# A change to a kernel

A Trainium2 kernel in raw Bass. Each change is traced through the code before it is run; then its result is given, and at the end why.

## The inputs

From the reference program:

~~~python
D_MODEL = 1024
BATCH = 1
SEQ = 512
DEPTH = 2
D_FF = 4 * D_MODEL
NORM_EPS = 1e-6
N_EVEN = (DEPTH + 1) // 2
N_ODD = DEPTH // 2
GDN_HEADS = 8
GDN_HEAD_DIM = 64
GDN_WIDTH = GDN_HEADS * GDN_HEAD_DIM
GDN_CONV = 4
GDN_CHUNK = 64
SC_WIDTH = D_MODEL - GDN_WIDTH
SC_CONV = 3
EVEN_IN = 4 * GDN_WIDTH + 2 * GDN_HEADS + 3 * SC_WIDTH
NSA_HEADS = 16
NSA_HEAD_DIM = D_MODEL // NSA_HEADS
NSA_KV_GROUPS = 4
NSA_HPG = NSA_HEADS // NSA_KV_GROUPS
NSA_KV_WIDTH = NSA_KV_GROUPS * NSA_HEAD_DIM
CMP_BLOCK = 32
CMP_STRIDE = 16
CMP_HIDDEN = 256
SEL_BLOCK = 64
N_SELECT = 16
WINDOW = 512
Q_BLOCK = 128
ODD_IN = NSA_HEADS * NSA_HEAD_DIM + 6 * NSA_KV_WIDTH + 3 * NSA_HEADS
ROPE_THETA = 500000.0
ROPE_DIM = NSA_HEAD_DIM // 4
N_HEADS = D_MODEL // 128
QK_NOPE_DIM = 64
QK_ROPE_DIM = 32
QK_HEAD_DIM = QK_NOPE_DIM + QK_ROPE_DIM
V_HEAD_DIM = 64
ATTN_WIDTH = N_HEADS * V_HEAD_DIM
Q_LORA_RANK = D_MODEL // 4
KV_LORA_RANK = D_MODEL // 4
ROPE_THETA_2 = 10000.0
N_BRANCHES = 2
def setup_inputs(seed=0):
    out = dict(first_inputs(seed))
    for name, value in second_inputs(seed + 1).items():
        if name != "x":
            out[name + "_2"] = value
    return out
def setup_inputs(seed=0):
    import zlib
    import numpy as np
    out = dict(_drawn_inputs(seed))
    spreads = {}
    factors = {'mix_norm': 4.146,
     'mlp_norm': 5.125,
     'final_norm': 5.281,
     'ev_o_norm': 8.0,
     'od_cmp_pos': 3.553,
     'norm_g_2': 4.035,
     'q_latent_g_2': 8.0,
     'kv_latent_g_2': 8.0,
     'w_uq_2': 3.502,
     'q_head_g_2': 8.0,
     'k_head_g_2': 8.0,
     'b_merge_2': 7.545}
    for name, (base, spread) in spreads.items():
        noise = np.random.default_rng([zlib.crc32(name.encode()), seed]).standard_normal(out[name].shape)
        drawn = base * np.exp(spread * noise) if base else spread * noise
        out[name] = jnp.asarray(drawn.astype(out[name].dtype))
    for name, factor in factors.items():
        out[name] = (out[name] * factor).astype(out[name].dtype)
    return out
~~~

## The kernel

This version passes the check below. Parts that the changes do not touch are left out, as marked.

~~~python
import numpy as np
from concourse import mybir
F32 = mybir.dt.float32
F32R = mybir.dt.float32r
BF16 = mybir.dt.bfloat16
ACT = mybir.ActivationFunctionType
ALU = mybir.AluOpType
AX = mybir.AxisListType.X
P = 128
T = 512
D = 1024
KT = D // P
NT = T // P
FF_PARTS = 4
RING = 3
TILES = 8
GEMM_BANKS = 4
EPS = 1e-6
GDN_H, GDN_D = 8, 64
NSA_H, NSA_D, NSA_G = 16, 64, 4
N_CMP = T // 16
KC_ROW = (T + 16) // 2
MLA_H, MLA_QK, MLA_NOPE, MLA_ROPE = 8, 96, 64, 32
FG = 4
ROPE_SWAP = np.roll(np.arange(MLA_ROPE), MLA_ROPE // 2)
LAYERS2 = 2
NEG = -1e30
NSA_HEADS = [4 * (2 * (j // 4) + s) + j % 4 for j in range(8) for s in range(2)]
def columns(widths):
    at, out = 0, {}
    for name, width in widths:
        out[name] = (at, width)
        at += width
    return out, at
COMMON, COMMON_N = columns([("ident", P), ("ones", P)])
# ... lines 36 to 38 left out
PHASE_N = max(PHASE0_N, PHASE1_N, PHASE2_N)
PARAMS, PARAMS_N = columns([
# ... lines 41 to 87 left out
    def pad(w, cols):
        return np.pad(w, ((0, 0), (0, cols - w.shape[1])))
    def add(tiles):
        tiles = list(tiles)
        assert len(tiles) % TILES == 0
        for n in range(0, len(tiles), TILES):
            blocks.append(np.concatenate(tiles[n:n + TILES], 1))
    def out_major(w):
        return [w[k:k + P, m:m + P] for m in range(0, w.shape[1], P) for k in range(0, w.shape[0], P)]
    def in_major(w):
        return [w[k:k + P, m:m + P] for k in range(0, w.shape[0], P) for m in range(0, w.shape[1], P)]
    def mlp(layer):
        up, down = inp["w_up"][layer], inp["w_down"][layer]
        for q in range(FF_PARTS):
            add(out_major(up[:, q * D:(q + 1) * D]))
            add(out_major(down[q * D:(q + 1) * D]))
# ... lines 104 to 150 left out
def parameter_array(inp):
    out = np.zeros((P, PARAMS_N), np.float32)
    def put(name, a, n=0):
        at = PARAMS[name][0] + n
        out[:a.shape[0], at:at + a.shape[1]] = a
    def tiles(v):
        return v.reshape(-1, P).T
# ... lines 158 to 164 left out
    put("o_norm", np.tile(inp["ev_o_norm"][0], 2)[:, None])
# ... lines 166 to 168 left out
    for k in range(2):
        put("cmp_k_w2", np.tile(inp["od_cmp_k_w2"][0][k * P:(k + 1) * P], (1, 2)), k * P)
# ... lines 171 to 173 left out
        put("q_latent", tiles(inp["q_latent_g_2"][l]), l * 2)
        put("kv_latent", tiles(inp["kv_latent_g_2"][l]), l * 2)
        for name in ("q_head", "k_head"):
            gain = inp[name + "_g_2"][l]
            put(name, np.concatenate([gain, gain[MLA_NOPE + ROPE_SWAP]])[:, None], l)
        for branch in range(2):
            put("merge", tiles(inp["b_merge_2"][l, branch]), (l * 2 + branch) * KT)
    return out
L2_ORDER = [4, 5, 6, 7, 0, 1, 2, 3]
BESIDE = {2: [("gT",)], 3: [("gc",)], 4: [("gl",)], 5: [("gcr",)], **{6 + p: [("bb", p)] for p in range(4)}, 10: []}
for n, i in enumerate(L2_ORDER):
    BESIDE[3 + n] = BESIDE[3 + n] + [("l2", i)]
NORMS = [0, 1, 2, 3, "final", 4, 5]
def plan_core():
    block, bank, split = {}, {}, {}
    uses, fills, turn, at = [0] * 8, [0] * 8, [0, 0], 0
    def use(key, pool):
        b = pool * GEMM_BANKS + turn[pool] % 4
        turn[pool] += 1
        take(key, b, pool == 1 and key[0] not in ("l2", "on", "lat", "hs2"))
    def take(key, b, announced=True):
        bank[key] = (b, uses[b], fills[b])
        uses[b] += 1
        fills[b] += announced
    def gemm(keys, blocks):
        nonlocal at
        for key in keys:
            block[key] = (at, at + blocks - 1)
            use(key, 0)
        at += blocks
    def scratch(*key):
        use(key, 1)
    def splits(*keys):
        for key in keys:
            split[key] = len(split)
    def norm(n):
        scratch("ssq", n)
        if n != "final":
            splits(*[("h", n, k) for k in range(KT)])
    def each(name, *rest, n):
        for m in range(n):
            gemm([(name, *rest, m)], 1)
    def mlp(layer):
        norm(2 * layer + 1)
        for q in range(FF_PARTS):
            each("up", layer, q, n=KT)
            splits(*[("a", layer, q, m) for m in range(KT)])
            each("down", layer, q, n=KT)
# ... lines 222 to 224 left out
    each("z", n=4)
    for i in range(4):
        for name in ("cg", "hs", "bg"):
            gemm([(name, i)], 1)
        splits(("yb", i))
    for t in range(12):
        for key in BESIDE.get(t, ()):
            scratch(*key)
    for c in range(NT):
        scratch("kt", c)
        scratch("vt", c)
    for p in range(4):
        for name in ("gcb", "kk", "qk"):
            for s in range(2):
                scratch(name, 2 * p + s)
        for level in range(7):
            for name in (("y", "dx") if level else ("xt",)):
                for s in range(2):
                    scratch(name, 2 * p + s, level)
        for s in range(2):
            scratch("u", 2 * p + s)
            scratch("w", 2 * p + s)
    for p in range(4):
        scratch("eg", p)
    for c in range(NT):
        if c:
            scratch("ws", c, 0)
# ... lines 252 to 300 left out
        for which in range(2):
# ... lines 302 to 307 left out
        for which in range(2):
# ... lines 309 to 332 left out
def halves(a, level, odd):
    return a.rearrange("p (g two e) -> p two g e", two=2, e=2 ** level)[:, odd]
def grouped(a, level):
    return a.rearrange("p (g e) -> p g e", e=2 ** level)
class Core:
    pass
def place(nc, c):
    at = (nc.sbuf_base + 63) // 64 * 64
    top = nc.sbuf_usable_end
    def put(name, shape, offset, dtype=F32):
        size = (4 * int(np.prod(shape[1:])) + 31) // 32 * 32
        assert offset + size <= top, (name, offset + size - top)
        return nc.alloc_sbuf_tensor_at(name, shape, dtype, offset=offset), offset + size
# ... lines 346 to 374 left out
    c.qkv, o = put("qkv", [P, 12, T], local)
    c.u, _ = put("u", [P, NT, T], local + 8 * 2048)
    c.z, o = put("z", [P, 4, T], o)
    c.egc, _ = put("egc", [P, 4, T], o)
    c.kb, o = put("kb", [P, 4, T], o)
    c.sc, _ = put("sc", [P, 3, T], o)
    c.wT, o = put("wT", [P, 4, T], o)
    c.X, _ = put("X", [P, 2, T], o)
    c.g_row, o = put("g_row", [P, T], o)
    c.e_row, o = put("e_row", [P, T], o)
    c.beta_row, o = put("beta_row", [P, T], o)
    c.gc_row, o = put("gc_row", [P, T], o)
    c.tok, o = put("tok", [P, 8, 32], o)
    c.S, o = put("S", [P, 4, GDN_D], o)
    c.notyet16, o = put("notyet16", [P, P], o, BF16)
    c.eye16, o = put("eye16", [P, P], o, BF16)
    assert o <= tail, o - tail
    c.kd, o = put("kd", [P, NT, T], h)
    c.gdn_o, _ = put("gdn_o", [P, 4, T], o)
    c.kbe, o = put("kbe", [P, NT, T], o)
    c.vb, o = put("vb", [P, NT, T], o)
    c.vnew, _ = put("vnew", [P, T], o)
    c.MT, o = put("MT", [P, 2, T], o)
    c.ML, o = put("ML", [P, 2, T], o)
    assert o == a
    c.AT0, _ = put("AT0", [P, 4, T], a)
    c.AT1, _ = put("AT1", [P, 4, T], a + 16384)
    c.q, o = put("q", [P, 8, T], local)
    c.ks, o = put("ks", [P, 2, T], o)
    c.kw, o = put("kw", [P, 2, T], o)
    c.v, o = put("v", [P, NT, T], o)
    c.gate_row, o = put("gate_row", [P, T], o)
    c.gate, o = put("gate", [P, NT, 48], o)
    c.kcb, o = put("kcb", [P, P], o)
    c.vcb, o = put("vcb", [P, 4, NSA_D], o)
# ... lines 410 to 447 left out
def add_semaphores(nc, ctx, c):
    def sem(name):
        return ctx.enter_context(nc.semaphore(name))
# ... lines 451 to 466 left out
    c.vector_step = sem("vector_step")
# ... lines 468 to 490 left out
    c.ml_ready = sem("ml_ready")
    c.xt_ready = sem("xt_ready")
# ... lines 493 to 512 left out
def program_tensor(pe, nc, c, block, bank, split):
    mm = nc.tensor.matmul
    ident, ones = c.common[:, 0:P], c.common[:, P:2 * P]
    sums = [0]
    def claim(key):
        b, n, _ = bank[key]
        if n:
            pe.wait_ge(c.bank_read[b], n)
        return c.psum[b]
    def fill(key):
        return c.bank_filled[bank[key][0]]
    def read(key):
        b, n, _ = bank[key]
        pe.wait_ge(c.bank_read[b], n + 1)
    def three(out, w_hi, w_lo, x_hi, x_lo, first, last):
        mm(out, w_hi, x_lo, start=first, stop=False)
        mm(out, w_lo, x_hi, start=False, stop=False)
        return mm(out, w_hi, x_hi, start=False, stop=last)
    def gemm(key, x_hi, x_lo, tile0=0, needs=None, cols=T, view=None):
# ... lines 532 to 546 left out
        outs = [claim(key) for key in keys]
# ... lines 548 to 561 left out
    def sum_squares(key, over, n=1, rows=P):
        out = claim(key)
        for k in range(n):
            i = sums[0]
            pe.wait_ge(c.sq_ready, i + 1)
            mm(out[0:rows, :], over, c.sq[0:rows, i % 2, :], start=k == 0, stop=k == n - 1).then_inc(c.sq_used, 1)
            sums[0] += 1
    def norm_sum(n):
        i = NORMS.index(n)
        out = claim(("ssq", n))
        pe.wait_ge(c.norm_sum, (i + 1) * (KT - 1))
        mm(out[:, :], ones, c.norm[:, i % 2, :], start=True, stop=True).then_inc(fill(("ssq", n)), 1)
    def tiles(t, n=KT, first=0):
        return [t[:, first + k, :] for k in range(n)]
    def parted(*key, first=0):
        return lambda k: pe.wait_ge(c.split_lo, split[(*key, first + k)] + 1)
    h_hi, h_lo = tiles(c.h_hi), tiles(c.h_lo)
    a_hi, a_lo = tiles(c.a_hi), tiles(c.a_lo)
    def mlp(layer):
        n = 2 * layer + 1
        for q in range(FF_PARTS):
            for m in range(KT):
                gemm(("up", layer, q, m), h_hi, h_lo, needs=parted("h", n) if q == m == 0 else None)
                if q == m == 0:
                    norm_sum(n)
            for m in range(KT):
                gemm(("down", layer, q, m), a_hi, a_lo, needs=parted("a", layer, q) if m == 0 else None)
# ... lines 589 to 597 left out
    for t in range(12):
        gemm((("cg", "hs", "bg")[t % 3], t // 3), h_hi, h_lo)
        for key in BESIDE.get(t, ()):
# ... lines 601 to 619 left out
            else:
                p = key[1]
                ins = mm(out[:, :], k0["pair_row"][0:8, p * P:p * P + P], c.beta_row[0:8, :], start=True, stop=True)
            ins.then_inc(fill(key), 1)
    pe.wait_ge(c.l2_ready, 8)
    for ch in range(NT):
        for name, first in (("kt", 4), ("vt", 8)):
            out = claim((name, ch))
            if name == "vt" and ch == 0:
                pe.wait_ge(c.silu_done, 12)
            for p in range(4):
                ins = nc.tensor.transpose(out[:, p * P:p * P + P], c.qkv[:, first + p, ch * P:ch * P + P], ident)
            ins.then_inc(fill((name, ch)), 1)
    read(("gcr",))
    for p in range(4):
        read(("bb", p))
    pe.wait_ge(c.notyet16_ready, 1)
    chunks = [slice(ch * P, ch * P + P) for ch in range(NT)]
    for p in range(4):
        for s in range(2):
            h = 2 * p + s
            out = claim(("gcb", h))
            mm(out[:, :], ident[0:8, h:h + 1].to_broadcast([8, P]), c.gc_row[0:8, :], start=True, stop=False)
            mm(out[:, :].rearrange("p (n i) -> p n i", n=NT), c.eye16[:, :], c.notyet16[:, :].unsqueeze(1).to_broadcast([P, NT, P]),
               start=False, stop=True).then_inc(fill(("gcb", h)), 1)
        for name in ("kk", "qk"):
            outs = [claim((name, 2 * p + s)) for s in range(2)]
            for t in chunks:
                for s in range(2):
                    r = slice(64 * s, 64 * s + 64)
                    right = c.kb[r, p, t] if name == "kk" else c.qkv[r, p, t]
                    ins = mm(outs[s][:, t], c.qkv[r, 4 + p, t], right, start=True, stop=True)
                    if t is chunks[-1]:
                        ins.then_inc(fill((name, 2 * p + s)), 1)
        for s in range(2):
            h = 2 * p + s
            out = claim(("xt", h, 0))
            pe.wait_ge(c.xt_ready, h + 1)
            for t in chunks:
                ins = nc.tensor.transpose(out[:, t], c.XT[:, s, t], ident)
            ins.then_inc(fill(("xt", h, 0)), 1)
        for level in range(1, 6):
            for s in range(2):
                h, n = 2 * p + s, (5 * p + level - 1) * 2 + s
                out = claim(("y", h, level))
                pe.wait_ge(c.ml_ready, n + 1)
                read(("dx", h, level - 1) if level > 1 else ("xt", h, 0))
                for t in chunks:
                    ins = mm(out[:, t], c.ML[:, s, t], c.X[:, s, t], start=True, stop=True)
                ins.then_inc(fill(("y", h, level)), 1)
            for s in range(2):
                h = 2 * p + s
                out = claim(("dx", h, level))
                read(("y", h, level))
                for ch, t in enumerate(chunks):
                    u = slice(ch * 64, ch * 64 + 64)
                    mm(grouped(out[:, u], level), c.XT[:, s, t], halves(c.Y[:, s, t], level, 0), start=True, stop=True)
                    v = slice(256 + ch * 64, 256 + ch * 64 + 64)
                    ins = mm(grouped(out[:, v], level), c.Y[:, s, t], halves(c.XT[:, s, t], level, 1), start=True, stop=True)
                ins.then_inc(fill(("dx", h, level)), 1)
        low, high = slice(0, 64), slice(64, P)
        for s in range(2):
            out = claim(("y", 2 * p + s, 6))
            read(("dx", 2 * p + s, 5))
            for ch in range(NT):
                ins = mm(out[high, ch * 64:ch * 64 + 64], c.MT[low, s, ch * P + 64:ch * P + P], c.X[low, s, ch * P:ch * P + 64],
                         start=True, stop=True)
            ins.then_inc(fill(("y", 2 * p + s, 6)), 1)
        for s in range(2):
            out = claim(("dx", 2 * p + s, 6))
            read(("y", 2 * p + s, 6))
            for ch in range(NT):
                ins = mm(out[low, ch * 64:ch * 64 + 64], c.Y[high, s, ch * 64:ch * 64 + 64], c.XT[high, s, ch * P + 64:ch * P + P],
                         start=True, stop=True)
            ins.then_inc(fill(("dx", 2 * p + s, 6)), 1)
        for s in range(2):
            h = 2 * p + s
            out = claim(("u", h))
# ... lines 698 to 701 left out
            for ch, t in enumerate(chunks):
                ins = mm(out[:, ch * 64:ch * 64 + 64], c.XT[:, s, t], c.vb[:, ch, h * 64:h * 64 + 64], start=True, stop=True)
            ins.then_inc(fill(("u", h)), 1)
            out = claim(("w", h))
            for ch, t in enumerate(chunks):
                ins = mm(out[64 * s:64 * s + 64, t], c.kbe[:, ch, h * 64:h * 64 + 64], c.XT[:, s, t], start=True, stop=True)
            ins.then_inc(fill(("w", h)), 1)
    for p in range(4):
        out = claim(("eg", p))
        mm(out[:, :], k0["pair_row"][0:8, p * P:p * P + P], c.gc_row[0:8, :], start=True, stop=True)\
            .then_inc(fill(("eg", p)), 1)
    for h in range(GDN_H):
        read(("w", h))
    pe.wait_ge(c.qe_ready, 4)
    for ch, t in enumerate(chunks):
        if ch:
            read(("ds", ch - 1))
            for s in range(2):
                out, r = claim(("ws", ch, s)), slice(64 * s, 64 * s + 64)
                for p in range(4):
                    ins = mm(out[:, p * 64:p * 64 + 64], c.wT[r, p, t], c.S[r, p, :], start=True, stop=True)
                ins.then_inc(fill(("ws", ch, s)), 1)
        out = claim(("o", ch))
        if ch:
# ... lines 726 to 728 left out
        for h in range(GDN_H):
# ... lines 730 to 733 left out
            ins = mm(o, c.vnew[:, h * 64:h * 64 + 64], (c.AT0, c.AT1)[h // 4][:, h % 4, t], start=ch == 0, stop=True)
        ins.then_inc(fill(("o", ch)), 1)
        out = claim(("ds", ch))
        for h in range(GDN_H):
            r, p = slice(64 * (h % 2), 64 * (h % 2) + 64), h // 2
            ins = mm(out[r, p * 64:p * 64 + 64], c.kd[:, ch, h * 64:h * 64 + 64], c.vnew[:, h * 64:h * 64 + 64],
                     start=True, stop=True)
        ins.then_inc(fill(("ds", ch)), 1)
        for m in (2 * ch, 2 * ch + 1):
            gemm(("outb", m), a_hi[4:8], a_lo[4:8], tile0=4 * (m % 2), needs=parted("yb") if m == 0 else None)
# ... lines 744 to 755 left out
    for tt in range(NT):
        ins = mm(out[:, tt:tt + 1], c.norm[0:1, NORMS.index(2) % 2, tt * P:tt * P + P], ones[0:1, 0:1], start=True, stop=True)
    ins.then_inc(fill(("rcol",)), 1)
    token_major([("v", tt) for tt in range(NT)], c.h_hi, c.h_lo, KT)
    for kv in range(2):
# ... lines 761 to 767 left out
    for tt in range(NT):
        ins = nc.tensor.transpose(out[:, 48 * tt:48 * tt + 48], c.gate_row[0:48, tt * P:tt * P + P], ident[0:48, 0:48])
    ins.then_inc(fill(("gateT",)), 1)
    pa = {n: c.params[:, a:a + w] for n, (a, w) in PARAMS.items()}
    out = claim(("kcb",))
    read(("cmp1", 0, 0))
    read(("cmp1", 0, 1))
    for k in range(2):
        ins = mm(out[:, 0:P], pa["cmp_k_w2"][:, k * P:k * P + P], c.hid_k[:, k, :], start=k == 0, stop=k == 1)
    ins.then_inc(fill(("kcb",)), 1)
    out = claim(("vcb",))
    read(("cmp1", 1, 0))
# ... lines 780 to 914 left out
        outs = [claim(("f", l, g)) for g in range(FG)]
# ... lines 916 to 936 left out
def x_final(eng, c, bank, n, k):
    if n == 0:
        eng.wait_ge(c.x_loaded[k // 2], 16)
        return
    if n == 4:
        eng.wait_ge(c.final_ready, k + 1)
        return
    key = {1: ("out", 0, k), 2: ("down", 0, FF_PARTS - 1, k), 3: ("out", 1, k), "final": ("down", 1, FF_PARTS - 1, k),
           5: ("out2", 0, k)}[n]
    b, use, _ = bank[key]
    eng.wait_ge(c.bank_read[b], use + 1)
def source_numbers(split):
    return {key: n for n, key in enumerate(k for k in split if k[0] in ("h", "ya", "cn", "m"))}
def program_scalar(act, nc, c, block, bank, split, n_blocks):
# ... lines 951 to 956 left out
    def weights(upto):
        while count["w"] <= min(upto, n_blocks - 1):
            b = count["w"]
            act.wait_ge(c.raw_loaded[b % RING], 16 * (b // RING + 1))
            if b >= RING:
                act.wait_ge(c.block_used, b - RING + 1)
            f(c.w_hi[:, b % RING, :], c.raw[:, b % RING, :], ACT.Copy).then_inc(c.w_hi_ready, 1)
            count["w"] += 1
    def product(key):
        weights(block[key][1] + 2)
        act.wait_ge(c.block_used, block[key][1] + 1)
        return c.psum[bank[key][0]]
    def filled(key):
        b, _, n = bank[key]
        act.wait_ge(c.bank_filled[b], n + 1)
        return c.psum[b]
    def read(key):
        b, n, _ = bank[key]
        act.wait_ge(c.bank_read[b], n + 1)
    def release(key):
        return c.bank_read[bank[key][0]]
    def step(ins):
        ins.then_inc(c.scalar_step, 1)
        count["step"] += 1
        act.wait_ge(c.scalar_step, count["step"])
    def square_buffer(i, sem, value):
        if reader[i % 2]:
            act.wait_ge(*reader[i % 2])
        reader[i % 2] = (sem, value)
        return c.sq[:, i % 2, :]
    def square(src, rows=P):
        i = count["sq"]
        f(square_buffer(i, c.sq_used, i + 1)[0:rows, :], src, ACT.Square).then_inc(c.sq_ready, 1)
        count["sq"] += 1
    def log_mean(dst, key, width, n=1, rows=P):
        count["used"] += n
        act.wait_ge(c.sq_used, count["used"])
        f(dst, c.psum[bank[key][0]][0:rows, :], ACT.Ln, bias=eps[0:rows, :], scale=1.0 / width).then_inc(release(key), 1)
    def rstds(keys, width, n=1):
        outs = [c.rstd[:, (count["rstd"] + i) % 2, :] for i in range(len(keys))]
        for key, out in zip(keys, outs):
            log_mean(out, key, width, n)
        for key, out in zip(keys, outs):
            read(key)
            f(out, out, ACT.Exp, scale=-0.5).then_inc(c.rstd_ready, 1)
        count["rstd"] += len(keys)
    def hi(key, dst, after=None):
        if after:
            read(after)
        elif key in source:
            act.wait_ge(c.split_src, source[key] + 1)
        f(dst, c.stage[:, split[key] % 3, :], ACT.Copy).then_inc(c.split_hi, 1)
    def norm_tile(n, k, split_too=True):
        slot = NORMS.index(n) % 2
# ... lines 1011 to 1013 left out
        else:
            i = count["norm_sq"]
            dst = square_buffer(i, c.norm_sum, i + 1)
            count["norm_sq"] += 1
        f(dst, c.x[:, k, :], ACT.Square).then_inc(c.norm_sq, 1)
        if split_too:
            h = 4 if n == "final" else n
            hi(("h", h, k), c.h_hi[:, k, :])
    def norm_root(n):
        out = c.norm[:, NORMS.index(n) % 2, :]
        f(out, filled(("ssq", n))[:, :], ACT.Ln, bias=eps, scale=1.0 / D).then_inc(release(("ssq", n)), 1)
        read(("ssq", n))
        f(out, out, ACT.Exp, scale=-0.5).then_inc(c.norm_ready, 1)
    def products_before_norm(n, *key):
        for m in range(KT):
            passed(*key, m)
            if m:
                norm_tile(n, m - 1)
        norm_tile(n, KT - 1)
    def passed(*key):
        weights(block[key][1] + 2)
# ... lines 1035 to 1060 left out
    for i in range(12):
        passed("qkv", i)
        act.wait_ge(c.conv_ready, i + 1)
        f(c.qkv[:, i, :], c.qkv[:, i, :], ACT.Silu).then_inc(c.silu_done, 1)
    for i in range(4):
        passed("z", i)
# ... lines 1067 to 1069 left out
    step(f(c.e_row[0:8, :], c.e_row[0:8, :], ACT.Exp, scale=-1.0))
    f(c.tiny[0:8, 0:1], pa["a_log"][0:8, :], ACT.Exp).then_inc(c.a_exp_ready, 1)
    f(c.e_row[0:8, :], c.e_row[0:8, :], ACT.Ln, bias=c.common[0:8, P:P + 1]).then_inc(c.g_ln_ready, 1)
    for t in range(12):
        passed(("cg", "hs", "bg")[t % 3], t // 3)
        if t and t % 3 == 0:
            hi(("yb", t // 3 - 1), c.a_hi[:, 3 + t // 3, :], after=("bg", t // 3 - 1))
        n = t - 3
        if 0 <= n + 1 < 8:
            square(c.qkv[:, L2_ORDER[n + 1], :])
        if 0 <= n < 8:
            if n >= 2:
                act.wait_ge(c.l2_ready, n - 1)
            rstds([("l2", L2_ORDER[n])], 1.0)
    hi(("yb", 3), c.a_hi[:, 7, :], after=("bg", 3))
    act.wait_ge(c.ekd_in, 1)
    f(c.tok[:, 3, :], c.tok[:, 7, :], ACT.Exp).then_inc(c.ekd_ready, 1)
    f(c.tok[:, 4, :], c.tok[:, 2, :], ACT.Exp).then_inc(c.egt_ready, 1)
    for p in range(4):
        for s in range(2):
            h = 2 * p + s
            out = filled(("gcb", h))
            for ch in range(NT):
                t = slice(ch * P, ch * P + P)
                ins = f(c.ML[:, s, t], out[:, t], ACT.Exp, bias=c.tok[:, 6, 8 * ch + h:8 * ch + h + 1])
            ins.then_inc(release(("gcb", h)), 1)
        for level in range(7):
            for s in range(2):
                key, dst = (("y", 2 * p + s, level), c.Y) if level else (("xt", 2 * p + s, 0), c.X)
                part = (slice(64, P), slice(0, NT * 64)) if level == 6 else (slice(0, P), slice(0, T))
                f(dst[:, s, :][part], filled(key)[part], ACT.Copy).then_inc(release(key), 1)
        for s in range(2):
            key, r = ("w", 2 * p + s), slice(64 * s, 64 * s + 64)
            f(c.wT[r, p, :], filled(key)[r, :], ACT.Copy).then_inc(release(key), 1)
    for p in range(4):
        f(c.egc[:, p, :], filled(("eg", p))[:, :], ACT.Exp).then_inc(release(("eg", p)), 1)
    for m in range(KT):
        passed("outb", m)
    read(("o", NT - 1))
    first = source[("ya", 0)]
    square(c.gdn_o[:, 0, :])
    square(c.gdn_o[:, 1, :])
    rstds([("on", 0), ("on", 1)], GDN_D)
    square(c.gdn_o[:, 2, :])
# ... lines 1114 to 1140 left out
    for kv in range(2):
        for m in range(2):
# ... lines 1143 to 1146 left out
            if kv:
                dst = c.hid_v[:, m, :].rearrange("p (g n c) -> p g n c", g=4, n=4)
                src = src.rearrange("p (g c) -> p g c", g=4).unsqueeze(2).to_broadcast([P, 4, 4, N_CMP])
            f(dst, src, ACT.Silu, bias=c.tiny[:, 8 + i:9 + i]).then_inc(release(key), 1)
    f(c.kcb[:, :], filled(("kcb",))[:, 0:P], ACT.Copy).then_inc(release(("kcb",)), 1)
    f(c.vcb[:, :, :].rearrange("p g d -> p (g d)"), filled(("vcb",))[:, 0:4 * NSA_D], ACT.Copy).then_inc(release(("vcb",)), 1)
    for qt in range(NT + 1):
        if qt < NT:
            act.wait_ge(c.cmp_shift, qt + 1)
            f(c.cmp_e[:, qt % 2, :], c.cmp_s[:, qt % 2, :], ACT.Exp).then_inc(c.cmp_exp, 1)
        if qt:
            key = ("pcT", qt - 1)
# ... lines 1159 to 1161 left out
    for i in range(len(items) + 2):
# ... lines 1163 to 1169 left out
        if 1 <= i <= len(items):
            j, s, qt = items[i - 1]
            for br in range(2):
                n, key, end = 2 * (i - 1) + br, ("t1", j, s, qt, br), (qt + 1) * P
                f(c.probT[:, n % 4, 0:end], filled(key)[:, 0:end], ACT.Copy).then_inc(release(key), 1)
        if i >= 2 and items[i - 2][1:] == (1, NT - 1):
            j = items[i - 2][0]
# ... lines 1177 to 1195 left out
        for which, name in enumerate(("cq", "ckv")):
# ... lines 1197 to 1211 left out
        def square_head(batch, i):
            h = 4 * (batch % 2) + i
            if batch < 2:
                read(("uq", l, h))
            else:
                read(("kn", l, h // 2))
                act.wait_ge(c.kpe_ready, l + 1)
            square((c.q2, c.k2)[batch // 2][0:MLA_QK, h, :], MLA_QK)
# ... lines 1220 to 1277 left out
def program_vector(dve, nc, c, block, bank, split):
    v = nc.vector
    tt_op, stt = v.tensor_tensor, v.scalar_tensor_tensor
    source = source_numbers(split)
    pa = {n: c.params[:, a:a + w] for n, (a, w) in PARAMS.items()}
    ident = c.common[:, 0:P]
    count = {"step": 0, "rstd": 0, "norm_sq": 0, "norm_sum": 0}
    def product(key):
        dve.wait_ge(c.block_used, block[key][1] + 1)
        return c.psum[bank[key][0]]
    def filled(key):
        b, _, n = bank[key]
        dve.wait_ge(c.bank_filled[b], n + 1)
        return c.psum[b]
    def read(key):
        b, n, _ = bank[key]
        dve.wait_ge(c.bank_read[b], n + 1)
    def release(key):
        return c.bank_read[bank[key][0]]
    def step(ins):
        ins.then_inc(c.vector_step, 1)
        count["step"] += 1
        dve.wait_ge(c.vector_step, count["step"])
    def rstd(rows=P):
        dve.wait_ge(c.rstd_ready, count["rstd"] + 1)
        count["rstd"] += 1
        return c.rstd[0:rows, (count["rstd"] - 1) % 2, :]
    def stage(key, writes=True):
        if writes and split[key] >= 3:
            dve.wait_ge(c.split_lo, split[key] - 2)
        return c.stage[:, split[key] % 3, :]
    def lo(key, hi, dst):
        dve.wait_ge(c.split_hi, split[key] + 1)
        tt_op(dst, stage(key, False), hi.bitcast(F32), ALU.subtract).then_inc(c.split_lo, 1)
    def norm_tile(n, k, gain=None):
        h, slot = 4 if n == "final" else n, NORMS.index(n) % 2
        if k < KT:
            x_final(dve, c, bank, n, k)
            if gain:
                v.tensor_scalar(stage(("h", h, k)), c.x[:, k, :], gain(k), None, ALU.mult).then_inc(c.split_src, 1)
        if k:
            count["norm_sq"] += 1
            if k > 1:
                add_square(slot)
            if gain:
                lo(("h", h, k - 1), c.h_hi[:, k - 1, :], c.h_lo[:, k - 1, :])
    def add_square(slot):
        i = count["norm_sum"]
        dve.wait_ge(c.norm_sq, count["norm_sq"])
        if i % (KT - 1):
            dve.wait_ge(c.norm_sum, i)
        tt_op(c.norm[:, slot, :], c.norm[:, slot, :], c.sq[:, i % 2, :], ALU.add).then_inc(c.norm_sum, 1)
        count["norm_sum"] += 1
    def gains(name, first):
        return lambda k: pa[name][:, first + k:first + k + 1]
    def root(n):
        i = NORMS.index(n)
        dve.wait_ge(c.norm_ready, i + 1)
        return c.norm[:, i % 2, :]
    def sums_before_norm(n, gain, *key):
        for m in range(KT):
            add_to_x((*key, m), m)
            norm_tile(n, m, gain)
        norm_tile(n, KT, gain)
    def add_to_x(key, m):
        out = product(key)
        tt_op(c.x[:, m, :], c.x[:, m, :], out[:, :], ALU.add).then_inc(release(key), 1)
# ... lines 1345 to 1371 left out
        key, u, y = ("qkv", i), c.sc[:, i % 2, :], c.qkv[:, i, :]
# ... lines 1373 to 1380 left out
        key = ("z", i)
        tt_op(c.z[:, i, :], product(key)[:, :], r, ALU.mult).then_inc(release(key), 1)
    dve.wait_ge(c.conv_ready, 12)
    for t in range(13):
# ... lines 1385 to 1409 left out
        for key in sorted(BESIDE.get(t - 1, ()), reverse=True):
# ... lines 1411 to 1418 left out
            if key[0] == "gT":
                v.tensor_copy(c.tok[:, 0:2, :].rearrange("p a b -> p (a b)"), out[:, 0:64]).then_inc(done, 1)
            elif key[0] == "gc":
                v.tensor_copy(c.tok[:, 2, :], out[:, 0:32]).then_inc(done, 1)
                read(key)
                v.tensor_scalar(c.tok[:, 6, :], c.tok[:, 2, :], -1.0, None, ALU.mult)
            elif key[0] == "gl":
                tt_op(c.tok[:, 7, :], out[:, 0:32], c.tok[:, 2, :], ALU.subtract).then_inc(done, 1)
                read(key)
                v.tensor_copy(c.tiny[:, 1:2], c.tok[:, 7, 0:1]).then_inc(c.ekd_in, 1)
            elif key[0] == "gcr":
                v.tensor_copy(c.gc_row[0:8, :], out[0:8, :]).then_inc(done, 1)
            else:
                p = key[1]
                dve.wait_ge(c.l2_ready, p + 1)
                tt_op(c.kb[:, p, :], out[:, :], c.qkv[:, 4 + p, :], ALU.mult).then_inc(done, 1)
    dve.wait_ge(c.egt_ready, 1)
    step(tt_op(c.tok[:, 5, :], c.tok[:, 4, :], c.tok[:, 1, :], ALU.mult))
    def by_head(a):
        return a.rearrange("p (h d) -> p h d", h=GDN_H)
    for ch in range(NT):
        def per_token(n):
            return c.tok[:, n, 8 * ch:8 * ch + 8].unsqueeze(2).to_broadcast([P, GDN_H, GDN_D])
        key = ("kt", ch)
        out = by_head(filled(key)[:, :])
        tt_op(by_head(c.kd[:, ch, :]), out, per_token(3), ALU.mult)
        tt_op(by_head(c.kbe[:, ch, :]), out, per_token(5), ALU.mult).then_inc(release(key), 1)
        key = ("vt", ch)
        tt_op(by_head(c.vb[:, ch, :]), by_head(filled(key)[:, :]), per_token(1), ALU.mult).then_inc(release(key), 1)
    def by_chunk(a):
        return a.rearrange("p (n i) -> p n i", n=NT)
    def level_mask(level):
        a = PHASE0["levels"][0] + level * P
        return c.phase0[:, a:a + P].unsqueeze(1).to_broadcast([P, NT, P])
    eye = ident.unsqueeze(1).to_broadcast([P, NT, P])
    a = PHASE0["notyet"][0]
    v.tensor_copy(c.eye16[:, :], ident)
    v.tensor_copy(c.notyet16[:, :], c.phase0[:, a:a + P]).then_inc(c.notyet16_ready, 1)
    for p in range(4):
        for s in range(2):
            h = 2 * p + s
            read(("gcb", h))
            tt_op(c.MT[:, s, :], filled(("kk", h))[:, :], c.ML[:, s, :], ALU.mult).then_inc(release(("kk", h)), 1)
        for s in range(2):
            h = 2 * p + s
            tt_op((c.AT0, c.AT1)[h // 4][:, h % 4, :], filled(("qk", h))[:, :], c.ML[:, s, :], ALU.mult).then_inc(release(("qk", h)), 1)
        for s in range(2):
            read(("kk", 2 * p + s))
            read(("qk", 2 * p + s))
            step(tt_op(by_chunk(c.ML[:, s, :]), by_chunk(c.MT[:, s, :]), level_mask(0), ALU.mult))
            tt_op(by_chunk(c.XT[:, s, :]), eye, by_chunk(c.ML[:, s, :]), ALU.subtract).then_inc(c.xt_ready, 1)
        for level in range(7):
            for s in range(2):
                if level < 5:
                    if level:
                        filled(("y", 2 * p + s, level))
                    else:
                        dve.wait_ge(c.xt_ready, 2 * p + s + 1)
                    tt_op(by_chunk(c.ML[:, s, :]), by_chunk(c.MT[:, s, :]), level_mask(level + 1), ALU.mult).then_inc(c.ml_ready, 1)
            for s in range(2) if level else ():
                key = ("dx", 2 * p + s, level)
                out, x, xt = filled(key), halves(c.X[:, s, :], level, 0), halves(c.XT[:, s, :], level, 1)
                if level < 6:
                    tt_op(x, x, grouped(out[:, 0:256], level), ALU.subtract)
                    tt_op(xt, xt, grouped(out[:, 256:T], level), ALU.subtract).then_inc(release(key), 1)
                else:
                    tt_op(xt[0:64], xt[0:64], grouped(out[0:64, 0:256], level), ALU.subtract).then_inc(release(key), 1)
        for s in range(2):
            key, h = ("u", 2 * p + s), 2 * p + s
            v.tensor_copy(c.u[:, :, h * 64:h * 64 + 64], filled(key)[:, 0:256].rearrange("p (n d) -> p n d", n=NT))\
                .then_inc(release(key), 1)
    for p in range(4):
        read(("eg", p))
        tt_op(c.qkv[:, p, :], c.qkv[:, p, :], c.egc[:, p, :], ALU.mult).then_inc(c.qe_ready, 1)
    for ch in range(NT):
        if ch:
            for s in range(2):
                key = ("ws", ch, s)
                half = [a.rearrange("p (a s d) -> p s a d", s=2, d=GDN_D)[:, s] for a in (c.vnew[:, :], c.u[:, ch, :])]
                out = filled(key)[:, 0:256].rearrange("p (a d) -> p a d", a=4)
# ... lines 1499 to 1503 left out
        key = ("o", ch)
        v.tensor_copy(c.gdn_o[:, :, t], filled(key)[:, :].rearrange("p (a i) -> p a i", a=4)).then_inc(release(key), 1)
        key = ("ds", ch)
        out = filled(key)[:, 0:256].rearrange("p (a d) -> p a d", a=4)
# ... lines 1508 to 1531 left out
    key = ("gl_gates",)
# ... lines 1533 to 1554 left out
    for name, dst in (("ks", c.ks), ("kw", c.kw)):
        for i in range(2):
            tt_op(dst[:, i, :], product((name, i))[:, :], r, ALU.mult).then_inc(release((name, i)), 1)
    v.tensor_copy(c.tiny[:, 20:24], filled(("rcol",))[:, 0:NT]).then_inc(release(("rcol",)), 1)
    read(("rcol",))
    for tt in range(NT):
        v.tensor_scalar(c.v[:, tt, :], product(("v", tt))[:, :], c.tiny[:, 20 + tt:21 + tt], None, ALU.mult)\
            .then_inc(release(("v", tt)), 1)
    for kv in range(2):
        for m in range(2):
            i = 8 + 2 * kv + m
            v.tensor_copy(c.tiny[:, i:i + 1], product(("cmp1", kv, m))[:, P:P + 1]).then_inc(c.hid_bias, 1)
    v.tensor_copy(c.gate[:, :, :].rearrange("p a b -> p (a b)"), filled(("gateT",))[:, 0:NT * 48]).then_inc(release(("gateT",)), 1)
    read(("gateT",))
    a = PHASE1["cmp_mask"][0]
    dve.wait_ge(c.phase1_loaded, 16)
    for qt in range(NT + 1):
        if qt < NT:
# ... lines 1573 to 1575 left out
            for s in range(2):
                key = ("sc", qt, s)
                half = c.cmp_s[:, qt % 2, :].rearrange("p (j s c) -> p s j c", s=2, c=N_CMP)[:, s]
                tt_op(half, filled(key)[:, 0:256].rearrange("p (j c) -> p j c", j=8), mask, ALU.add).then_inc(release(key), 1)
            read(("sc", qt, 0))
            read(("sc", qt, 1))
            step(v.reduce_max(c.stat[:, b, :], sc, axis=AX))
            step(v.tensor_scalar(c.stat[:, b, :], c.stat[:, b, :], -1e20, None, ALU.max))
            tt_op(sc, sc, c.stat[:, b, :].unsqueeze(2).to_broadcast([P, NSA_H, N_CMP]), ALU.subtract).then_inc(c.cmp_shift, 1)
        if qt:
            q, b = qt - 1, 4 * ((qt - 1) % 2)
# ... lines 1587 to 1598 left out
        key, b = ("rope", i), 2 * (i % 2)
# ... lines 1600 to 1637 left out
        for which, name in enumerate(("cq", "ckv")):
# ... lines 1639 to 1642 left out
        pe_rows, swapped, key, k_gain = slice(MLA_NOPE, MLA_QK), slice(MLA_QK, P), ("kpe", l, 0), pa["k_head"][:, l:l + 1]
# ... lines 1644 to 1650 left out
        def group_out(g):
            key = ("uf", l, g)
            tt_op(c.u_f[:, g, :], product(key)[:, :], r, ALU.mult).then_inc(release(key), 1)
# ... lines 1654 to 1747 left out
def count_squares(l):
    before = 8 + 4
    return before + (l + 1) * 4 + l * 2 * MLA_H
def build(nc, in_x, in_weights, in_common, in_phase0, in_phase1, in_phase2, in_params, out):
# ... lines 1752 to 1755 left out
    with ctx:
# ... lines 1757 to 1759 left out
        c.psum = [ctx.enter_context(nc.psum_tensor(f"bank{i}", [P, T], F32)) for i in range(8)]
# ... lines 1761 to 1784 left out
        def _(pool):
            def low_part(slot):
                return nc.gpsimd.tensor_tensor(c.w_lo[:, slot, :], c.raw[:, slot, :], c.w_hi[:, slot, :].bitcast(F32),
                                               ALU.subtract)
            with pool.Fori(0, n_blocks // RING) as turn:
                for slot in range(RING):
                    pool.wait_ge(c.w_hi_ready, turn * RING + slot + 1)
                    low_part(slot).then_inc(c.w_lo_ready, 1)
            for b in range(n_blocks // RING * RING, n_blocks):
                pool.wait_ge(c.w_hi_ready, b + 1)
                low_part(b % RING).then_inc(c.w_lo_ready, 1)
        @blocks.scalar
        def _(act):
            program_scalar(act, nc, c, block, bank, split, n_blocks)
        @blocks.vector
        def _(dve):
            program_vector(dve, nc, c, block, bank, split)
        @blocks.tensor
        def _(pe):
            program_tensor(pe, nc, c, block, bank, split)
def kernel(**inputs):
# ... lines 1806 to 1814 left out
    args = [nc.dram_tensor(name, a.shape, F32, kind="ExternalInput").ap() for name, a in arrays.items()]
    out = nc.dram_tensor("out", (D, T), F32, kind="ExternalOutput").ap()
# ... lines 1817 to 1820 left out
~~~

## The check

Each version is built for the chip and then run in the instruction-level simulator with its race detector on. The run must end, and the outputs must be finite and agree with the reference within bounds. A version can fail by a data race, a semaphore race, a deadlock, NaN or inf, wrong values, a read of memory that it has not written, or a refusal by the build. The simulator fills memory that was never written with NaN and refuses most reads of bytes that still belong to an earlier tile.

## Change 1, to the kernel above

~~~diff
--- before.py
+++ after.py
@@ -183,6 +183,7 @@
 BESIDE = {2: [("gT",)], 3: [("gc",)], 4: [("gl",)], 5: [("gcr",)], **{6 + p: [("bb", p)] for p in range(4)}, 10: []}
 for n, i in enumerate(L2_ORDER):
     BESIDE[3 + n] = BESIDE[3 + n] + [("l2", i)]
+DECAYED = ("gcb", "qk", "kk")
 NORMS = [0, 1, 2, 3, "final", 4, 5]
 def plan_core():
     block, bank, split = {}, {}, {}
@@ -190,7 +191,7 @@
     def use(key, pool):
         b = pool * GEMM_BANKS + turn[pool] % 4
         turn[pool] += 1
-        take(key, b, pool == 1 and key[0] not in ("l2", "on", "lat", "hs2"))
+        take(key, b, key[0] in DECAYED or pool == 1 and key[0] not in ("l2", "on", "lat", "hs2"))
     def take(key, b, announced=True):
         bank[key] = (b, uses[b], fills[b])
         uses[b] += 1
@@ -234,9 +235,9 @@
         scratch("kt", c)
         scratch("vt", c)
     for p in range(4):
-        for name in ("gcb", "kk", "qk"):
+        for name in DECAYED:
             for s in range(2):
-                scratch(name, 2 * p + s)
+                use((name, 2 * p + s), 0)
         for level in range(7):
             for name in (("y", "dx") if level else ("xt",)):
                 for s in range(2):
@@ -386,6 +387,7 @@
     c.gc_row, o = put("gc_row", [P, T], o)
     c.tok, o = put("tok", [P, 8, 32], o)
     c.S, o = put("S", [P, 4, GDN_D], o)
+    MT_0, o = put("MT_0", [P, 2, T], o)
     c.notyet16, o = put("notyet16", [P, P], o, BF16)
     c.eye16, o = put("eye16", [P, P], o, BF16)
     assert o <= tail, o - tail
@@ -394,7 +396,8 @@
     c.kbe, o = put("kbe", [P, NT, T], o)
     c.vb, o = put("vb", [P, NT, T], o)
     c.vnew, _ = put("vnew", [P, T], o)
-    c.MT, o = put("MT", [P, 2, T], o)
+    MT_1, o = put("MT_1", [P, 2, T], o)
+    c.MT = [MT_0, MT_1]
     c.ML, o = put("ML", [P, 2, T], o)
     assert o == a
     c.AT0, _ = put("AT0", [P, 4, T], a)
@@ -635,22 +638,22 @@
         read(("bb", p))
     pe.wait_ge(c.notyet16_ready, 1)
     chunks = [slice(ch * P, ch * P + P) for ch in range(NT)]
+    def decayed(p, name, heads=(0, 1)):
+        for s in heads:
+            h, r = 2 * p + s, slice(64 * s, 64 * s + 64)
+            out = claim((name, h))
+            if name == "gcb":
+                mm(out[:, :], ident[0:8, h:h + 1].to_broadcast([8, P]), c.gc_row[0:8, :], start=True, stop=False)
+                ins = mm(out[:, :].rearrange("p (n i) -> p n i", n=NT), c.eye16[:, :],
+                         c.notyet16[:, :].unsqueeze(1).to_broadcast([P, NT, P]), start=False, stop=True)
+            else:
+                for t in chunks:
+                    right = c.kb[r, p, t] if name == "kk" else c.qkv[r, p, t]
+                    ins = mm(out[:, t], c.qkv[r, 4 + p, t], right, start=True, stop=True)
+            ins.then_inc(fill((name, h)), 1)
+    for name in DECAYED:
+        decayed(0, name)
     for p in range(4):
-        for s in range(2):
-            h = 2 * p + s
-            out = claim(("gcb", h))
-            mm(out[:, :], ident[0:8, h:h + 1].to_broadcast([8, P]), c.gc_row[0:8, :], start=True, stop=False)
-            mm(out[:, :].rearrange("p (n i) -> p n i", n=NT), c.eye16[:, :], c.notyet16[:, :].unsqueeze(1).to_broadcast([P, NT, P]),
-               start=False, stop=True).then_inc(fill(("gcb", h)), 1)
-        for name in ("kk", "qk"):
-            outs = [claim((name, 2 * p + s)) for s in range(2)]
-            for t in chunks:
-                for s in range(2):
-                    r = slice(64 * s, 64 * s + 64)
-                    right = c.kb[r, p, t] if name == "kk" else c.qkv[r, p, t]
-                    ins = mm(outs[s][:, t], c.qkv[r, 4 + p, t], right, start=True, stop=True)
-                    if t is chunks[-1]:
-                        ins.then_inc(fill((name, 2 * p + s)), 1)
         for s in range(2):
             h = 2 * p + s
             out = claim(("xt", h, 0))
@@ -667,6 +670,11 @@
                 for t in chunks:
                     ins = mm(out[:, t], c.ML[:, s, t], c.X[:, s, t], start=True, stop=True)
                 ins.then_inc(fill(("y", h, level)), 1)
+            if p < 3:
+                if level <= 2:
+                    decayed(p + 1, "gcb", (level - 1,))
+                elif level <= 4:
+                    decayed(p + 1, DECAYED[level - 2])
             for s in range(2):
                 h = 2 * p + s
                 out = claim(("dx", h, level))
@@ -682,7 +690,7 @@
             out = claim(("y", 2 * p + s, 6))
             read(("dx", 2 * p + s, 5))
             for ch in range(NT):
-                ins = mm(out[high, ch * 64:ch * 64 + 64], c.MT[low, s, ch * P + 64:ch * P + P], c.X[low, s, ch * P:ch * P + 64],
+                ins = mm(out[high, ch * 64:ch * 64 + 64], c.MT[p % 2][low, s, ch * P + 64:ch * P + P], c.X[low, s, ch * P:ch * P + 64],
                          start=True, stop=True)
             ins.then_inc(fill(("y", 2 * p + s, 6)), 1)
         for s in range(2):
@@ -1085,19 +1093,23 @@
     act.wait_ge(c.ekd_in, 1)
     f(c.tok[:, 3, :], c.tok[:, 7, :], ACT.Exp).then_inc(c.ekd_ready, 1)
     f(c.tok[:, 4, :], c.tok[:, 2, :], ACT.Exp).then_inc(c.egt_ready, 1)
+    def decays(p, s):
+        h = 2 * p + s
+        out = filled(("gcb", h))
+        for ch in range(NT):
+            t = slice(ch * P, ch * P + P)
+            ins = f(c.MT[p % 2][:, s, t], out[:, t], ACT.Exp, bias=c.tok[:, 6, 8 * ch + h:8 * ch + h + 1])
+        ins.then_inc(release(("gcb", h)), 1)
+    decays(0, 0)
+    decays(0, 1)
     for p in range(4):
-        for s in range(2):
-            h = 2 * p + s
-            out = filled(("gcb", h))
-            for ch in range(NT):
-                t = slice(ch * P, ch * P + P)
-                ins = f(c.ML[:, s, t], out[:, t], ACT.Exp, bias=c.tok[:, 6, 8 * ch + h:8 * ch + h + 1])
-            ins.then_inc(release(("gcb", h)), 1)
         for level in range(7):
             for s in range(2):
                 key, dst = (("y", 2 * p + s, level), c.Y) if level else (("xt", 2 * p + s, 0), c.X)
                 part = (slice(64, P), slice(0, NT * 64)) if level == 6 else (slice(0, P), slice(0, T))
                 f(dst[:, s, :][part], filled(key)[part], ACT.Copy).then_inc(release(key), 1)
+            if p < 3 and 1 <= level <= 2:
+                decays(p + 1, level - 1)
         for s in range(2):
             key, r = ("w", 2 * p + s), slice(64 * s, 64 * s + 64)
             f(c.wT[r, p, :], filled(key)[r, :], ACT.Copy).then_inc(release(key), 1)
@@ -1454,18 +1466,19 @@
     a = PHASE0["notyet"][0]
     v.tensor_copy(c.eye16[:, :], ident)
     v.tensor_copy(c.notyet16[:, :], c.phase0[:, a:a + P]).then_inc(c.notyet16_ready, 1)
+    def decay(p, name):
+        for s in range(2):
+            h, key = 2 * p + s, (name, 2 * p + s)
+            decays = c.MT[p % 2][:, s, :]
+            read(("gcb", h) if name == "qk" else ("qk", h))
+            dst = decays if name == "kk" else (c.AT0, c.AT1)[h // 4][:, h % 4, :]
+            tt_op(dst, filled(key)[:, :], decays, ALU.mult).then_inc(release(key), 1)
+    decay(0, "qk")
+    decay(0, "kk")
     for p in range(4):
         for s in range(2):
-            h = 2 * p + s
-            read(("gcb", h))
-            tt_op(c.MT[:, s, :], filled(("kk", h))[:, :], c.ML[:, s, :], ALU.mult).then_inc(release(("kk", h)), 1)
-        for s in range(2):
-            h = 2 * p + s
-            tt_op((c.AT0, c.AT1)[h // 4][:, h % 4, :], filled(("qk", h))[:, :], c.ML[:, s, :], ALU.mult).then_inc(release(("qk", h)), 1)
-        for s in range(2):
             read(("kk", 2 * p + s))
-            read(("qk", 2 * p + s))
-            step(tt_op(by_chunk(c.ML[:, s, :]), by_chunk(c.MT[:, s, :]), level_mask(0), ALU.mult))
+            step(tt_op(by_chunk(c.ML[:, s, :]), by_chunk(c.MT[p % 2][:, s, :]), level_mask(0), ALU.mult))
             tt_op(by_chunk(c.XT[:, s, :]), eye, by_chunk(c.ML[:, s, :]), ALU.subtract).then_inc(c.xt_ready, 1)
         for level in range(7):
             for s in range(2):
@@ -1474,7 +1487,7 @@
                         filled(("y", 2 * p + s, level))
                     else:
                         dve.wait_ge(c.xt_ready, 2 * p + s + 1)
-                    tt_op(by_chunk(c.ML[:, s, :]), by_chunk(c.MT[:, s, :]), level_mask(level + 1), ALU.mult).then_inc(c.ml_ready, 1)
+                    tt_op(by_chunk(c.ML[:, s, :]), by_chunk(c.MT[p % 2][:, s, :]), level_mask(level + 1), ALU.mult).then_inc(c.ml_ready, 1)
             for s in range(2) if level else ():
                 key = ("dx", 2 * p + s, level)
                 out, x, xt = filled(key), halves(c.X[:, s, :], level, 0), halves(c.XT[:, s, :], level, 1)
@@ -1483,6 +1496,8 @@
                     tt_op(xt, xt, grouped(out[:, 256:T], level), ALU.subtract).then_inc(release(key), 1)
                 else:
                     tt_op(xt[0:64], xt[0:64], grouped(out[0:64, 0:256], level), ALU.subtract).then_inc(release(key), 1)
+            if p < 3 and 3 <= level <= 4:
+                decay(p + 1, DECAYED[level - 2])
         for s in range(2):
             key, h = ("u", 2 * p + s), 2 * p + s
             v.tensor_copy(c.u[:, :, h * 64:h * 64 + 64], filled(key)[:, 0:256].rearrange("p (n d) -> p n d", n=NT))\
~~~

### Trace

1. The hunks in order.
- `DECAYED = ("gcb", "qk", "kk")` is new and reverses kk and qk.
- `use` announces those keys on any pool.
- The plan gives them pool 0 (banks 0-3) instead of pool 1 (banks 4-7).
- `place` adds `MT_0` after `c.S`. The old MT place becomes `MT_1`, and `c.MT` is now a list.
- Tensor: `decayed(p, name, heads)` runs for pair 0 before the loop, then for pair p+1 inside levels 1 to 4 of pair p. Level 6 reads `c.MT[p % 2]`.
- Scalar: the Exp goes to `c.MT[p % 2]` instead of `c.ML`. Pair p+1 is done at levels 1 and 2 of pair p.
- Vector: `decay` writes AT from qk, then MT in place from kk. Pair p+1 is done at levels 3 and 4. The head of each pair keeps only `read(("kk", ...))`, the step and the XT write.

2. Does the plan's bank order match the claim order? Take the pool 0 turn as r. Pair 0 gets gcb0 r, gcb1 r+1, qk0 r+2, qk1 r+3, kk0 r, kk1 r+1. Pair 1 gets gcb2 r+2, gcb3 r+3, qk2 r, qk3 r+1, kk2 r+2, kk3 r+3. PE claims gcb head 0 at level 1 and gcb head 1 at level 2, `DECAYED[1]` = qk at level 3 and `DECAYED[2]` = kk at level 4. The order is the same for pairs 1, 2 and 3, and `outb` follows. Each key has one fill and one release, so the counters agree. `bank_filled` is already indexed with 4 to 7, and the plan keeps eight `fills` entries; the declaration is left out.

3. Can the claims deadlock? For pair 0, kk0 needs gcb0 released, which ACT does in `decays(0, 0)`. kk1 needs gcb1, likewise. gcb2 needs qk0, released by `decay(0, "qk")`. At level 3 of pair 0, qk2 needs kk0, already released. At level 4, kk2 and kk3 need gcb2 and gcb3, which ACT released at levels 1 and 2 after copying y. At level 1 of pair 1, gcb4 needs qk2, released by Vector at level 3 of pair 0. PE stands between y and dx when it claims, and ACT's y copy waits for no dx of the same level. Vector reaches level 3 by consuming dx 1 and 2, which PE issues without needing the level 3 qk release. Pair 3 prefetches nothing on any of the three engines. No cycle appears.

4. Is the arithmetic the same? ACT leaves the decay in MT. `decay(0, "qk")` waits `read(("gcb", h))` and writes AT = qk * decay. `decay(0, "kk")` waits `read(("qk", h))`, so the AT operation has finished with MT, and writes MT = kk * decay over the identical range. The step waits `read(("kk", ...))`. The products are unchanged.

5. Does the MT reuse two pairs later collide? ACT writes pair 2 into `MT_0` at level 1 of pair 1. The readers of pair 0's MT were Vector's mask operations and PE's y at level 6. ACT had waited on `filled(("y", ..., 5))`, which PE issues after `ml_ready` of the last mask, and on both `filled(("y", ..., 6))`. Both kinds of reader are ordered before the write.

6. Who held the bytes? `MT_0` takes 2*512*4 = 4096 bytes above `c.S`, pushing the two bf16 tiles up. The assertion is against `tail`, whose definition is left out, so the total cannot be formed. `MT_1` sits where MT sat; kd, kbe and vb take 24576 bytes and MT_1 plus ML 8192, so `assert o == a` is unchanged. `vnew` overlays `MT_1`, whose last PE read is pair 3's y level 6. Vector waits for dx level 6 before leaving that pair. Each MT half is written by ACT before Vector reads it.

7. The ML write used to follow ACT's Exp. Its first write in a pair is now Vector's step. The last PE reader in the previous pair is y level 5. Vector waited for dx level 5, which PE issued later, and the Trainium skill's TensorE page states that MATMULs complete in program order. That closes ML.

8. Which waits went with the removed head block? Formerly Vector began each pair with `read(("gcb", h))` and `filled(("kk", h))` for that pair. PE issued those matmuls after the whole previous pair, so they proved that PE had finished every use of XT. Now kk of pair 1 is filled and released at level 4 of pair 0, so `read(("kk", 2))` and `read(("kk", 3))` hold long before pair 0 ends. Who still reads XT then?

9. PE's tail of pair 0 runs u(0), w(0), u(1), w(1). u reads `c.XT[:, s, t]` as the left operand and w reads it as the right operand, over all four chunks. The increments are `fill(("u", h))` and `fill(("w", h))`. w is consumed by ACT: `f(c.wT[r, p, :], filled(key)[r, :], ACT.Copy)`. Vector waits only for u: `filled(("u", 0))`, then `filled(("u", 1))`.

10. Slot s = 0 of pair 1: Vector writes `c.XT[:, 0, :]` after it has seen u(1). w(0) is ahead of u(1) on PE and has completed. This slot is ordered.

11. Slot s = 1 of pair 1: Vector's sequence after `filled(("u", 1))` is the u copy, `read(("kk", 2))`, a step, the XT slot 0 write, `read(("kk", 3))`, a step, and `tt_op(by_chunk(c.XT[:, s, :]), ...)` into slot 1. The steps wait on `vector_step`, Vector's own counter. w(1) comes after u(1) on PE and first does `claim(("w", 1))`, which may itself wait for a reader. Vector has no `read(("w", 1))` and no filled wait on w. Could another edge cover it? PE's next fill after w(1) that reaches Vector is y level 1 of pair 1, and its wait in Vector comes after the XT write. PE's wait for `xt_ready` orders PE behind Vector, the wrong direction. The left-out tensor lines before u can delay PE but cannot give Vector a wait. The Vector text from the u copy to the XT write is printed in full. So w(1)'s reads of XT slot 1 and pair 1's write of it are unordered. The same holds for w(3) and w(5).

12. Remaining places. The old kk and qk loops interleaved row halves in separate banks; the new loop does head 0 then head 1, again in separate banks. `egc` overlays kb, and every kk read ends before eg. X is written by ACT after an xt that follows the tail on PE. AT slots go to distinct heads and are written once.

13. Ranking. The missing edge in step 11 exists on every schedule as an absent order, even where w(1) usually finishes during Vector's intervening operations, and a race detector that follows semaphores should report it between pairs 0 and 1. The space assertion is only a possibility. The forecast is a data race on `c.XT[:, 1, :]`.

Verdict before the run: it fails with a data race (chance of passing: 8 in 100).

### Result

The version failed with a data race.

~~~text
RaceCondition: Single-core race (core 0)
WRITE(XT_60) without proper synchronization with prior op READ(XT_60) which is PE instruction #952, but this WRITE is only synchronized with PE instructions through #951.
Prior Instruction I-8350 :  PE Matmult wait:S[bank_read_6]>=13 out=[dt.float32@bank6_set+32768:[[512, 64], [1, 128]]] in=[dt.float32@XT_60_set+512:[[1024, 128], [1, 128]], dt.float32@kbe_89_set+64:[[2048, 128], [1, 64]]] start_tensor_calc=True stop_tensor_calc=True tile_size=(128, 64) tile_position=(0, 64) 
Current Instruction I-3945 : DVE TensorTensor wait:S[vector_step]>=63 out=[dt.float32@XT_60_set+512:[[1024, 128], [1, 512]]] in=[dt.float32@common_55_set:[[256, 128], [0, 4], [1, 128]], dt.float32@ML_93_set+512:[[1024, 128], [1, 512]]] op=AluOpType.subtract  update:S[xt_ready]++1
~~~

## Trying a fix

Step 11 found it: PE instruction #952, the head 1 w matmul into `bank6` at partition 64, reads `XT_60_set+512`, while Vector's subtract I-3945 is ordered only through #951. Vector must wait for the previous pair's w fill before each XT write; `filled` supplies that.

~~~diff
--- before.py
+++ after.py
@@ -1480,4 +1480,6 @@
             read(("kk", 2 * p + s))
             step(tt_op(by_chunk(c.ML[:, s, :]), by_chunk(c.MT[p % 2][:, s, :]), level_mask(0), ALU.mult))
+            if p:
+                filled(("w", 2 * p - 2 + s))
             tt_op(by_chunk(c.XT[:, s, :]), eye, by_chunk(c.ML[:, s, :]), ALU.subtract).then_inc(c.xt_ready, 1)
         for level in range(7):
~~~

The fill of w follows its last XT read on PE, so both slots are ordered at pairs 1 to 3. No cycle arises: w(1) reuses the bank of dx(1, 6) and w(0) that of y(1, 6), released before Vector's wait by Vector and ACT. The next fill of each bank follows the counted one on PE. No bytes are added. A second missing edge, later than this first report, is the remaining risk. Chance of passing: 88 in 100.

The patched version passed the check.

The run confirms that the fill wait gives the missing order, with no deadlock or second fault in the simulator (not run on a chip). It cures the fault. "before each XT write" is too wide: slot 0 was already ordered through u, as step 10 shows, so only the wait for slot 1 adds an order. The wait stands after the step and directly before the XT write, so the ML mask of slot 1 does not wait for w of head 1.

## Why change 1 failed

The rule is that a write must be ordered after every earlier read of the bytes. The Trainium skill's overview calls unsynchronised concurrent access to the same memory a real hazard, so a chip is exposed too; whether `w` would lose the race there is not run. Before the change, Vector's `filled(("kk", h))` and `filled(("qk", h))` at the head of a pair followed the previous pair's `w` on PE and protected `c.XT`.

The trace in hindsight. The forecast was right. Step 11 decided it; steps 8 to 10 led there.

One list is incomplete. Step 5 says "The readers of pair 0's MT were Vector's mask operations and PE's y at level 6". The `qk` and `kk` products in `decay` read it as well. They precede the masks on Vector and are waited for through `read(("qk", h))` and `read(("kk", ...))`, so its closing holds.

Recounted, 4096, 24576 and 8192 bytes and the bank turns hold. Step 6 left `assert o <= tail` open because `tail` is left out; the failing version got past it into the race detector. The patched version, with the same plan, settles the deadlock question of step 3 and the MT reuse of step 5 for the simulator.

To carry over. When matmuls are moved ahead of the previous iteration's tail, list every buffer whose earlier reads the consumer's wait on their result also covered. Then check each buffer slot against the last matmul that reads it, here `w` after `u`.
